# A change to a kernel

A Trainium2 kernel in raw Bass. Each change is traced through the code before it is run; then its result is given, and at the end why.

## The inputs

From the reference program:

~~~python
D_MODEL = 1024
BATCH = 1
SEQ = 512
DEPTH = 1
DEC_BATCH = 1
DEC_SEQ = 32
PAST_LEN = 1024
CHUNK = 64
N_META = 16
CONV_CH = 512
CONV_WIDTH = 31
SB_HEADS = 8
SB_HEAD_DIM = 64
SB_WIDTH = SB_HEADS * SB_HEAD_DIM
MIX_WIDTH = CONV_CH + SB_WIDTH
IN_WIDTH = 2 * CONV_CH + 3 * SB_WIDTH
Q_BLOCK = 128
N_GROUPS = 4
EXPERTS_PER_GROUP = 8
N_EXPERTS = N_GROUPS * EXPERTS_PER_GROUP
TOP_K = 2
D_EXPERT = 256
EPS = 1e-6
kernel_name = 'hymba_conformer_stickbreak_hmoe_stream'
_drawn_inputs = setup_inputs
def setup_inputs(seed: int = 0) -> dict:
    key = jax.random.key(seed)
    ks = jax.random.split(key, 24)
    f32 = jnp.float32
    nrm = lambda k, shape, s: jax.random.normal(k, shape, f32) * s
    return {
        'x_prompt': nrm(ks[0], (BATCH, SEQ, D_MODEL), 1.0),
        'x_sample': nrm(ks[1], (DEC_BATCH, DEC_SEQ, D_MODEL), 1.0),
        'cache_k': nrm(ks[2], (DEPTH, DEC_BATCH, PAST_LEN, SB_HEADS, SB_HEAD_DIM), 1.0),
        'cache_v': nrm(ks[3], (DEPTH, DEC_BATCH, PAST_LEN, SB_HEADS, SB_HEAD_DIM), 1.0),
        'cache_conv': nrm(ks[4], (DEPTH, DEC_BATCH, CONV_WIDTH - 1, CONV_CH), 0.5),
        'meta_tokens': nrm(ks[5], (N_META, D_MODEL), 1.0),
        'g_mix': 1.0 + nrm(ks[6], (DEPTH, D_MODEL), 0.02),
        'w_in': nrm(ks[7], (DEPTH, D_MODEL, IN_WIDTH), D_MODEL ** -0.5),
        'conv_w': nrm(ks[8], (DEPTH, CONV_WIDTH, CONV_CH), CONV_WIDTH ** -0.5),
        'conv_b': nrm(ks[9], (DEPTH, CONV_CH), 0.02),
        'conv_ln_g': 1.0 + nrm(ks[10], (DEPTH, CONV_CH), 0.02),
        'conv_ln_b': nrm(ks[11], (DEPTH, CONV_CH), 0.02),
        'g_sb': 1.0 + nrm(ks[12], (DEPTH, SB_WIDTH), 0.02),
        'w_out': nrm(ks[13], (DEPTH, MIX_WIDTH, D_MODEL), MIX_WIDTH ** -0.5),
        'g_ffn': 1.0 + nrm(ks[14], (DEPTH, D_MODEL), 0.02),
        'w_router_group': nrm(ks[15], (DEPTH, D_MODEL, N_GROUPS), D_MODEL ** -0.5),
        'b_router_group': nrm(ks[16], (DEPTH, N_GROUPS), 0.01),
        'w_router_expert': nrm(ks[17], (DEPTH, D_MODEL, N_EXPERTS), D_MODEL ** -0.5),
        'b_router_expert': nrm(ks[18], (DEPTH, N_EXPERTS), 0.01),
        'w_expert_in': nrm(ks[19], (DEPTH, N_EXPERTS, D_MODEL, 2 * D_EXPERT), D_MODEL ** -0.5),
        'w_expert_out': nrm(ks[20], (DEPTH, N_EXPERTS, D_EXPERT, D_MODEL), D_EXPERT ** -0.5),
        'g_final': 1.0 + nrm(ks[21], (D_MODEL,), 0.02),
    }
def setup_inputs(seed=0):
    import zlib
    import numpy as np
    out = dict(_drawn_inputs(seed))
    spreads = {}
    factors = {'conv_ln_b': 3.663,
     'g_ffn': 2.726,
     'b_router_group': 8.0,
     'b_router_expert': 4.091,
     'g_final': 2.749}
    for name, (base, spread) in spreads.items():
        noise = np.random.default_rng([zlib.crc32(name.encode()), seed]).standard_normal(out[name].shape)
        drawn = base * np.exp(spread * noise) if base else spread * noise
        out[name] = __import__('jax').numpy.asarray(drawn.astype(out[name].dtype))
    for name, factor in factors.items():
        out[name] = (out[name] * factor).astype(out[name].dtype)
    return out
~~~

## The kernel

This version passes the check below. Parts that the changes do not touch are left out, as marked.

~~~python
from contextlib import ExitStack
import concourse.bass as bass
from concourse import mybir
ALU = mybir.AluOpType
ACT = mybir.ActivationFunctionType
AX = mybir.AxisListType
F32 = mybir.dt.float32
BF16 = mybir.dt.bfloat16
I32 = mybir.dt.int32
U32 = mybir.dt.uint32
P = 128
D = 1024
KD = D // P
CC = 512
NI = CC // P
HEADS, HD = 8, 64
META, SEQ, TS, PAST = 16, 512, 32, 1024
TP = META + SEQ
S0 = TP + 16
COLS = S0 + TS
HALF = COLS // 2
ROWS = [P, P, P, P, COLS - 4 * P]
NC = len(ROWS)
TAPS = 31
HIST = TAPS - 1
UW = HIST + TP + HIST + TS
US = HIST + TP
EPS = 1e-6
NEG = -1.0e30
ZCLAMP = 30.0
NG, EPG, NE, FE = 4, 8, 32, 256
TILE = 64
NTILE = COLS // TILE
BIGF = 65536.0
PAIRS = NE // 2
RING = 3
LN_VAR, LN_ROOT = 4, 7
WSLOTS = 6
def build(nc, x_prompt, x_sample, cache_k, cache_v, cache_conv, meta, g_mix, w_in, conv_w, conv_b,
          ln_g, ln_b, g_sb, w_out, g_ffn, w_rg, b_rg, w_re, b_re, w_ei, w_eo, g_fin,
          y_p, y_s, nk_p, nv_p, ncv_p, nk_s, nv_s, ncv_s):
    with ExitStack() as ctx:
        def sb(name, shape, dt=F32):
            return ctx.enter_context(nc.sbuf_tensor(name, shape, dt))
        def sem(name):
            return ctx.enter_context(nc.semaphore(name))
        ps = ctx.enter_context(nc.psum_tensor("ps", [P, 8, 512], F32))
# ... lines 48 to 58 left out
        ident = sb("ident", [P, P])
# ... lines 60 to 68 left out
        stat_o = sb("stat_o", [P, NC * HEADS])
        nhalf = sb("nhalf", [P, 1])
        valid = sb("valid", [P, NC])
        mixt = ht
        qt = qk[:, 0:NI, :]
        kt = qk[:, NI:2 * NI, :]
        h2t = qk
# ... lines 76 to 78 left out
        def part(lo, n):
            return big[:, lo:lo + n]
# ... lines 81 to 108 left out
        wi = [t[:, 0:4096].rearrange("p (k n) -> p k n", k=KD) for t in slots]
        wo = [t[:, 4096:6144].rearrange("p (k n) -> p k n", k=2) for t in slots]
        xg = [cw[:, 1024 * b:1024 * b + 1024] for b in range(3)]
        yg = [cw[:, 3072 + 1024 * b:4096 + 1024 * b] for b in range(3)]
        rest = lowf[:, 12288:14256]
        xt = [t.rearrange("p (k t) -> p k t", k=KD) for t in (cw[:, 6144:7168], cw[:, 7168:8192], rest[:, 0:1024])]
        sil = [rest[:, 1024 + 128 * b:1152 + 128 * b].rearrange("p (k t) -> p k t", k=2) for b in range(2)]
        act2 = [rest[:, 1280 + 128 * b:1408 + 128 * b].rearrange("p (k t) -> p k t", k=2) for b in range(2)]
        tab = rest[:, 1536:1536 + 4 * PAIRS].rearrange("p (g f) -> p g f", f=4)
        idx = [rest[:, 1600 + b:1601 + b].bitcast(I32) for b in range(3)]
        oidx = [rest[:, 1604 + b:1605 + b].bitcast(I32) for b in range(3)]
        gat = [rest[:, 1608 + b:1609 + b] for b in range(3)]
        fill = cw[:, 0:576]
        def rt(lo, n):
            return cw[:, 1024 + lo:1024 + lo + n]
        lg = rt(0, NC * 36).rearrange("p (c n) -> p c n", c=NC)
# ... lines 125 to 130 left out
        io32 = rt(1792, NE)
        io4 = rt(1824, NG)
        colid = rt(1832, NC)
        bias36 = rt(1840, 36)
        gex = rt(1880, NC * NG)
        og = rt(1904, NC * NG)
        ent = [rt(1936 + 20 * b, 20).rearrange("p (c f) -> p c f", f=4) for b in range(2)]
# ... lines 138 to 141 left out
        cnt = sb("cnt", [1, NE + 1], I32)
# ... lines 143 to 147 left out
        h2_dram = nc.dram_tensor("h2_dram", (COLS, D), F32, kind="Internal").ap()
        tab_dram = nc.dram_tensor("tab_dram", (COLS * NE, 4), F32, kind="Internal").ap()
        y_dram = nc.dram_tensor("y_dram", (2 * COLS, D), F32, kind="Internal").ap()
# ... lines 151 to 159 left out
        router_loaded = sem("router_loaded")
        wi_loaded = [sem(f"wi_loaded{q}") for q in range(2 * RING)]
# ... lines 162 to 210 left out
        res_done = sem("res_done")
# ... lines 212 to 224 left out
        ent_ready = sem("ent_ready")
# ... lines 226 to 230 left out
        pe_passed = sem("pe_passed")
        pool_passed = sem("pool_passed")
        idx_ready = sem("idx_ready")
        oidx_ready = sem("oidx_ready")
        gathered = [sem(f"gathered{b}") for b in range(3)]
        xg_turned = sem("xg_turned")
        xt_ready = sem("xt_ready")
        gu_done = sem("gu_done")
        sil_ready = sem("sil_ready")
        act_ready = sem("act_ready")
        y_done = sem("y_done")
        yg_ready = sem("yg_ready")
        scattered = [sem(f"scattered{b}") for b in range(3)]
        y_loaded = [sem(f"y_loaded{c}") for c in range(NC)]
        gfn_loaded = sem("gfn_loaded")
        sum_ready = sem("sum_ready")
        ssq3_ready = sem("ssq3_ready")
# ... lines 248 to 253 left out
        N_CONST = 18
# ... lines 255 to 266 left out
        NS = len(steps)
        sums = [sum(not st["last"] for st in steps[:s + 1]) for s in range(NS)]
        unit_bank = lambda unit: 6 + unit if unit < 2 else 4 + unit % 2
        block = ctx.enter_context(nc.Block())
        def pair_loop(eng, step, tail=0):
            for g in range(RING):
                step(g, g, 0)
            rounds = (PAIRS - tail) // RING
            with eng.Fori(1, rounds) as n:
                for s in range(RING):
                    step(n * RING + s, s, n)
            for g in range(rounds * RING, PAIRS):
                step(g, g % RING, g // RING)
        def peeled(g):
            return isinstance(g, int)
        @block.sync
        def _(sp):
            xp = x_prompt[0]
            sp.dma_start(x[0:META, 0, :], meta).then_inc(x_loaded[0], 16)
# ... lines 286 to 336 left out
            sp.wait_ge(small_stored, 16 * 8)
            sp.dma_start(wrt[:, :, 0:NG], w_rg[0].rearrange("(k p) n -> p k n", p=P)).then_inc(router_loaded, 16)
            sp.dma_start(wrt[:, :, NG:], w_re[0].rearrange("(k p) n -> p k n", p=P)).then_inc(router_loaded, 16)
            sp.dma_start(gff, g_ffn[0:1].broadcast_to([P, D])).then_inc(router_loaded, 16)
            def load_pair(g, s, n):
                for half in range(2):
                    q = 2 * s + half
                    if not peeled(g) or g >= RING:
                        sp.wait_ge(y_done, g - RING + 1)
                    e = bass.ds(g * 2 + half, 1)
                    sp.dma_start(wi[q], w_ei[0, e].rearrange("a (k p) n -> p (a k) n", p=P)).then_inc(wi_loaded[q], 16)
                    sp.dma_start(wo[q], w_eo[0, e].rearrange("a (k p) n -> p (a k) n", p=P)).then_inc(wo_loaded[q], 16)
            for g in range(2):
                load_pair(g, g, 0)
            sp.wait_ge(res_done, NC)
            sp.dma_start(bias36[:, 0:NG], b_rg[0:1].broadcast_to([P, NG])).then_inc(router_loaded, 16)
            sp.dma_start(bias36[:, NG:], b_re[0:1].broadcast_to([P, NE])).then_inc(router_loaded, 16)
            for c in range(NC):
                sp.wait_ge(h2_ready, c + 1)
                sp.dma_start(h2_dram[P * c:P * c + ROWS[c], :], h2[c % 2][0:ROWS[c], :]).then_inc(h2_stored[c % 2], 16)
            sp.wait_ge(ent_ready, 1)
            sp.wait_ge(h2_stored[0], 16 * 3)
            sp.wait_ge(h2_stored[1], 16 * 2)
            load_pair(2, 2, 0)
            sp.wait_ge(tab_stored, 16 * 2 * NC)
            for half in range(2):
                sp.dma_start(tab[TILE * half:TILE * half + TILE], tab_dram[0:TILE * NE, :].rearrange(
                    "(s h g) f -> h s g f", h=2, g=PAIRS)[half]).then_inc(tab_loaded, 16)
            with sp.Fori(1, PAIRS // RING) as n:
                for s in range(RING):
                    load_pair(n * RING + s, s, n)
            for g in range(PAIRS // RING * RING, PAIRS):
                load_pair(g, g % RING, g // RING)
            sp.wait_ge(y_done, PAIRS)
            sp.dma_start(gfn, g_fin.rearrange("(a d) -> a d", a=1).broadcast_to([P, D])).then_inc(gfn_loaded, 16)
            for b in range(3):
                sp.wait_ge(scattered[b], 16 * len(range(b, PAIRS, 3)))
            for c in range(NC):
                for k, dst in enumerate((y0[c], y1[c])):
                    lo = k * COLS + P * c
                    if c < 4:
                        sp.dma_start(dst, y_dram[lo:lo + P, :]).then_inc(y_loaded[c], 16)
                    else:
                        sp.dma_start(dst[0:16, :], y_dram[lo:lo + 16, :]).then_inc(y_loaded[c], 16)
                        sp.dma_start(dst[32:64, :], y_dram[lo + 32:lo + 64, :]).then_inc(y_loaded[c], 16)
            for c in range(NC):
                sp.wait_ge(yo_ready, c + 1)
# ... lines 384 to 392 left out
        def _(pool):
            done = [0]
            def const(ins):
                done[0] += 1
                ins.then_inc(const_ready, 1)
            def settled():
                pool.wait_ge(const_ready, done[0])
# ... lines 400 to 412 left out
            def keep(t, op, mult, fill=0.0):
                const(pool.affine_select(out=t, in_=t, pattern=[[-mult, P]], compare_op=op, fill=fill,
                                         base=0, channel_multiplier=mult))
# ... lines 416 to 423 left out
            def root(t):
                roots[0] += 1
                pool.wait_ge(var_ready, roots[0])
                pool.tensor_tensor(t, t, nhalf[0:t.shape[0], :].broadcast_to(list(t.shape)), ALU.pow).then_inc(rstd_ready, 1)
# ... lines 428 to 459 left out
            for c in range(NC):
                root(stat[0:ROWS[c], 32 + c:33 + c])
            pool.wait_ge(res_done, NC)
            pool.memset(fill, BIGF).then_inc(zero_ready, 1)
            pool.iota(io32, [[1, NE]], base=0, channel_multiplier=0, allow_small_or_imprecise_dtypes=True).then_inc(zero_ready, 1)
            pool.iota(ecol, [[1, PAIRS], [PAIRS, 2]], base=0, channel_multiplier=0, allow_small_or_imprecise_dtypes=True).then_inc(zero_ready, 1)
            pool.iota(io4, [[1, NG]], base=0, channel_multiplier=0, allow_small_or_imprecise_dtypes=True).then_inc(zero_ready, 1)
            pool.iota(colid, [[P, NC]], base=0, channel_multiplier=1, allow_small_or_imprecise_dtypes=True).then_inc(zero_ready, 1)
            pool.memset(lg[:, 4, :], 0.0).then_inc(zero_ready, 1)
            pool.memset(ent[0], 0.0).then_inc(zero_ready, 1)
            pool.memset(ent[1], 0.0).then_inc(zero_ready, 1)
            pool.wait_ge(zero_ready, 1)
            pool.dma_start(tab_dram.rearrange("(p r) f -> p (r f)", p=P), fill).then_inc(tab_filled, 16)
            pool.wait_ge(tab_filled, 16)
            pool.wait_ge(ent_ready, 1)
            for k in range(2):
                for c in range(NC):
                    w = ROWS[c]
                    pool.indirect_dma_start(
                        out=tab_dram, out_offset=bass.IndirectOffsetOnAxis(ap=adr[k][0:w, c:c + 1].bitcast(U32), axis=0),
                        in_=ent[k][0:w, c, :], in_offset=None, bounds_check=COLS * NE - 1,
                        oob_is_err=False).then_inc(tab_stored, 16)
            pool.wait_ge(tab_loaded, 16 * 2)
            pool.wait_ge(h2_stored[0], 16 * 3)
            pool.wait_ge(h2_stored[1], 16 * 2)
            pool.memset(cw[:, 0:3072], 0.0).then_inc(pool_chain, 1)
            pool.wait_ge(pool_chain, 3)
            def gather(g, s, n):
                g1 = bass.ds(g, 1)
                if not peeled(g) or g >= RING:
                    pool.wait_ge(yg_ready, g - RING + 1)
                if not peeled(g) or g >= RING:
                    pool.wait_ge(xg_turned, g - RING + 1)
                pool.tensor_copy(idx[s], tab[:, g1, 0:1].rearrange("p a f -> p (a f)")).then_inc(idx_ready, 1)
                pool.tensor_copy(gat[s], tab[:, g1, 2:3].rearrange("p a f -> p (a f)")).then_inc(idx_ready, 1)
                pool.wait_ge(idx_ready, g * 2 + 2)
                pool.sem_inc(pool_passed, 1)
                pool.indirect_dma_start(
                    out=xg[s], out_offset=None, in_=h2_dram,
                    in_offset=bass.IndirectOffsetOnAxis(ap=idx[s].bitcast(U32), axis=0),
                    bounds_check=COLS - 1, oob_is_err=False).then_inc(gathered[s], 16)
            def scatter(g, s, n):
                if not peeled(g) or g >= RING:
                    pool.wait_ge(scattered[s], n * 16)
                pool.tensor_copy(oidx[s], tab[:, bass.ds(g, 1), 1:2].rearrange("p a f -> p (a f)")).then_inc(oidx_ready, 1)
                pool.wait_ge(oidx_ready, g + 1)
                pool.wait_ge(yg_ready, g + 1)
                pool.sem_inc(pool_passed, 1)
                pool.indirect_dma_start(
                    out=y_dram, out_offset=bass.IndirectOffsetOnAxis(ap=oidx[s].bitcast(U32), axis=0),
                    in_=yg[s], in_offset=None, bounds_check=2 * COLS - 1,
                    oob_is_err=False).then_inc(scattered[s], 16)
            def step(g, s, n):
                if not peeled(g) or g >= RING:
                    scatter(g - RING, s, n - 1)
                gather(g, s, n)
            pair_loop(pool, step)
            for g in range(PAIRS - RING, PAIRS):
                scatter(g, g % RING, g // RING)
            for c in range(NC):
                w = ROWS[c]
                pool.wait_ge(y_loaded[c], 32 if c < 4 else 64)
                pool.tensor_tensor(y0[c][0:w, :], y0[c][0:w, :], y1[c][0:w, :], ALU.add).then_inc(y01_ready, 1)
                if c >= 1:
# ... lines 524 to 526 left out
        def _(pe):
            pe.wait_ge(const_ready, N_CONST)
            pe.wait_ge(vec_loaded, 16 * 5)
            pe.transpose(ps[:, 4, 0:24], vecrow[0:24, :], ident[0:24, 0:24]).then_inc(small_turned, 1)
            def turn_input(c):
                w = ROWS[c]
                pe.wait_ge(h_ready, c + 1)
                if c >= 2:
                    pe.wait_ge(ht_ready, c - 1)
                pt = ps[:, 2 * (c % 2):2 * (c % 2) + 2, :].rearrange("p b (k t) -> p (b k) t", t=P)
                for k in range(KD):
                    mm = pe.transpose(pt[:, k, 0:w], h1[c % 2][0:w, P * k:P * k + P], ident[0:w, 0:w])
                mm.then_inc(h_turned, 1)
            def values(c):
                if c == 0:
                    pe.wait_ge(wv_loaded, 16)
                    pe.wait_ge(small_ready, 3)
                if c >= 2:
                    pe.wait_ge(v_ready, c - 1)
                w = ROWS[c]
                pe.wait_ge(ht_ready, c + 1)
                for k in range(KD):
                    mm = pe.matmul(ps[0:w, 4 + c % 2, :], ht[:, k, P * c:P * c + w], wv[:, k, :],
                                   start=k == 0, stop=k == KD - 1)
                mm.then_inc(v_done, 1)
# ... lines 552 to 669 left out
            def variance():
                pe.wait_ge(devsq_ready, NI)
                for half in range(2):
                    for i in range(NI):
                        mm = pe.matmul(ps[:, 4 + half, 0:HALF], nones[:, :],
                                       lnsq[:, i, HALF * half:HALF * half + HALF],
                                       start=i == 0, stop=i == NI - 1)
                mm.then_inc(var_done, 1)
# ... lines 678 to 714 left out
            def project(c):
                w = ROWS[c]
                if c >= 2:
                    pe.wait_ge(x2_ready, c - 1)
                for n in range(2):
                    for k in range(KD):
                        mm = pe.matmul(ps[0:w, 4 + 2 * (c % 2) + n, :], mixt[:, k, P * c:P * c + w],
                                       wout[:, k, 512 * n:512 * n + 512], start=k == 0, stop=k == KD - 1)
                mm.then_inc(res_done, 1)
            def turn_h2(c):
                w = ROWS[c]
                pe.wait_ge(h2_ready, c + 1)
                if c >= 1:
                    pe.wait_ge(h2t_ready, c)
                else:
                    pe.wait_ge(co_ready, 2)
                pt = ps[:, 0:2, :].rearrange("p b (k t) -> p (b k) t", t=P)
                for k in range(KD):
                    mm = pe.transpose(pt[:, k, 0:w], h2[c % 2][0:w, P * k:P * k + P], ident[0:w, 0:w])
                mm.then_inc(h2_turned, 1)
            def logits(c):
                if c == 0:
                    pe.wait_ge(router_loaded, 16 * 3)
                    pe.wait_ge(mixb_ready, NC)
                w = ROWS[c]
                pe.wait_ge(h2t_ready, c + 1)
                for k in range(KD):
                    mm = pe.matmul(ps[0:w, 2, 36 * c:36 * c + 36], h2t[:, k, P * c:P * c + w], wrt[:, k, :],
                                   start=k == 0, stop=k == KD - 1, skip_group_check=True)
                mm.then_inc(logit_done, 1)
# ... lines 745 to 764 left out
            def turn(g, s, n):
                pe.wait_ge(gathered[s], n * 16 + 16)
                if not peeled(g) or g >= 1:
                    pe.wait_ge(xt_ready, g)
                for k in range(KD):
                    mm = pe.transpose(ps[:, k // 4, P * (k % 4):P * (k % 4) + P], xg[s][:, P * k:P * k + P], ident[:, :])
                mm.then_inc(xg_turned, 1)
            def gate_up(g, s, n, half):
# ... lines 773 to 778 left out
                for m in range(4):
                    for k in range(KD):
                        mm = pe.matmul(ps[:, 2 + half, TILE * m:TILE * m + TILE], wi[q][:, k, P * m:P * m + P],
                                       xt[s][:, k, TILE * half:TILE * half + TILE],
                                       start=k == 0, stop=k == KD - 1, skip_group_check=True)
                mm.then_inc(gu_done, 1)
            def down(g, s, n):
                for half in range(2):
                    pe.wait_ge(wo_loaded[2 * s + half], n * 16 + 16)
                pe.wait_ge(act_ready, g * 2 + 2)
                if not peeled(g) or g >= 1:
                    pe.wait_ge(yg_ready, g)
                for m in range(2):
                    for k in range(2):
                        for half in range(2):
                            mm = pe.matmul(ps[TILE * half:TILE * half + TILE, 4 + m, :], act2[half][:, k, :],
                                           wo[2 * s + half][:, k, 512 * m:512 * m + 512], start=k == 0, stop=k == 1,
                                           skip_group_check=True)
                mm.then_inc(y_done, 1)
            def step(g, s, n):
                if not (peeled(g) and g == PAIRS - 1):
                    turn(g + 1, (s + 1) % RING, n if s + 1 < RING else n + 1)
                gate_up(g, s, n, 0)
                if not (peeled(g) and g == 0):
                    down(g - 1, (s - 1) % RING, n if s > 0 else n - 1)
                gate_up(g, s, n, 1)
            pe.wait_ge(ent_ready, 1)
            turn(0, 0, 0)
            pair_loop(pe, step, tail=1)
            down(PAIRS - 1, (PAIRS - 1) % RING, (PAIRS - 1) // RING)
        @block.scalar
        def _(act):
            def square_sum(out, src, acc):
                return act.activation(out, src, ACT.Square, accum_out=acc)
            def sumsq_input(c):
                w = ROWS[c]
                act.wait_ge(x_loaded[c], 32 if c in (0, 4) else 16)
                if c >= 1:
                    act.wait_ge(ssq_ready, c)
                square_sum(sq1[0:w, :], x[0:w, c, :], stat[0:w, c:c + 1]).then_inc(ssq_ready, 1)
            def copy_v(c):
                w = ROWS[c]
                act.wait_ge(v_done, c + 1)
                act.copy(v[0:w, c, :], ps[0:w, 4 + c % 2, :]).then_inc(v_ready, 1)
# ... lines 823 to 837 left out
            for i in range(NI):
                act.wait_ge(proj_done, 9 + 2 * i)
                act.activation(kt[:, i, :].rearrange("p (a t) -> p a t", a=2), ps[:, 0:2, 0:HALF], ACT.Copy).then_inc(qk_done, 1)
                act.wait_ge(proj_done, 10 + 2 * i)
                act.activation(qt[:, i, :].rearrange("p (a t) -> p a t", a=2), ps[:, 2:4, 0:HALF], ACT.Copy,
# ... lines 843 to 847 left out
            def weights(s):
                st = steps[s]
                (r0, r1), n = st["rows"], st["n"]
                act.wait_ge(zr_ready, s + 1)
                if s >= 3:
                    act.wait_ge(av_done, s - 2)
                act.activation(wt[s % 3][r0:r1, 0:n], ps[r0:r1, s % 4, 0:n], ACT.Exp).then_inc(w_ready, 1)
# ... lines 855 to 888 left out
            def copy_h2t(c):
                w = ROWS[c]
                act.wait_ge(h2_turned, c + 1)
                act.copy(h2t[:, :, P * c:P * c + w],
                         ps[:, 0:2, :].rearrange("p b (k t) -> p (b k) t", t=P)[:, :, 0:w]).then_inc(h2t_ready, 1)
# ... lines 894 to 907 left out
            def silu(g, half):
                act.wait_ge(gu_done, g * 2 + half + 1)
                if not peeled(g) or g >= 1:
                    act.wait_ge(act_ready, g * 2 + half - 1)
                act.activation(sil[half], ps[:, 2 + half, 0:2 * TILE].rearrange("p (k t) -> p k t", k=2),
                               ACT.Silu).then_inc(sil_ready, 1)
            def gated_rows(g, s, n):
                act.wait_ge(y_done, g + 1)
                if not peeled(g) or g >= RING:
                    act.wait_ge(scattered[s], n * 16)
                act.activation(yg[s].rearrange("p (m n) -> p m n", m=2), ps[:, 4:6, :],
                               ACT.Copy, scale=gat[s]).then_inc(yg_ready, 1)
            def step(g, s, n):
                silu(g, 0)
                if not (peeled(g) and g == 0):
                    gated_rows(g - 1, (s - 1) % RING, n if s > 0 else n - 1)
                silu(g, 1)
            pair_loop(act, step, tail=1)
            gated_rows(PAIRS - 1, (PAIRS - 1) % RING, (PAIRS - 1) // RING)
            for c in range(NC):
                w = ROWS[c]
                act.wait_ge(sum_ready, c + 1)
                if c >= 1:
# ... lines 931 to 933 left out
        def _(dve):
            chain = [0]
            rooted = [0]
            def halves(t):
                return t.rearrange("p (a t) -> p a t", a=2)
            def link(ins):
                chain[0] += 1
                ins.then_inc(dve_chain, 1)
                dve.wait_ge(dve_chain, chain[0])
            def rstd(dst, src, scale):
                dve.tensor_scalar(dst, src, scale, EPS, ALU.mult, ALU.add).then_inc(var_ready, 1)
                rooted[0] += 1
                dve.wait_ge(rstd_ready, rooted[0])
            def scale_input(c):
                w = ROWS[c]
                dve.wait_ge(ssq_ready, c + 1)
                rstd(stat[0:w, 24 + c:25 + c], stat[0:w, c:c + 1], 1.0 / D)
                if c >= 2:
                    dve.wait_ge(h_turned, c - 1)
                dve.tensor_scalar(h1[c % 2][0:w, :], x[0:w, c, :], stat[0:w, 24 + c:25 + c], None,
                                  ALU.mult).then_inc(h_ready, 1)
            def copy_ht(c):
                w = ROWS[c]
                dve.wait_ge(h_turned, c + 1)
                pt = ps[:, 2 * (c % 2):2 * (c % 2) + 2, :].rearrange("p b (k t) -> p (b k) t", t=P)
                dve.tensor_tensor(ht[:, :, P * c:P * c + w], pt[:, :, 0:w],
                                  vt[:, 0:KD].unsqueeze(2).broadcast_to([P, KD, w]), ALU.mult).then_inc(ht_ready, 1)
            scale_input(0)
            scale_input(1)
# ... lines 963 to 967 left out
            CW = UW - HIST
            def tap(i, j):
                if j == 0:
                    link(dve.tensor_scalar(conv[:, i, :], u[:, i, 0:CW], cwt[:, i, 0:1], None, ALU.mult))
                else:
                    link(dve.scalar_tensor_tensor(conv[:, i, :], u[:, i, j:j + CW], cwt[:, i, j:j + 1],
                                                  conv[:, i, :], ALU.mult, ALU.add))
                if j == TAPS - 1:
                    for dst, src in ((yc[:, i, 0:TP], conv[:, i, 0:TP]), (yc[:, i, S0:COLS], conv[:, i, US:US + TS])):
                        dve.tensor_scalar(dst, src, vt[:, 8 + i:9 + i], None, ALU.add).then_inc(yc_ready, 1)
# ... lines 978 to 989 left out
            def deviations():
                dve.wait_ge(mean_done, 1)
                dve.wait_ge(yc_ready, 2 * NI)
                for i in range(NI):
                    dve.scalar_tensor_tensor(halves(yc[:, i, :]), ps[:, 4:6, 0:HALF], 1.0 / CC,
                                             halves(yc[:, i, :]), ALU.mult, ALU.add).then_inc(dev_ready, 1)
            def variances():
                dve.wait_ge(var_done, 1)
                dve.tensor_scalar(halves(lnv), ps[:, 4:6, 0:HALF], -1.0 / CC, EPS, ALU.mult, ALU.add).then_inc(lnv_ready, 1)
            def layer_norm():
                dve.wait_ge(lnr_done, 1)
                dve.wait_ge(lnv_ready, 1)
                link(dve.tensor_tensor(lnt, lnr, lnr, ALU.mult))
                link(dve.tensor_tensor(lnt, lnt, lnv, ALU.mult))
                link(dve.tensor_scalar(lnt, lnt, -0.5, 1.5, ALU.mult, ALU.add))
                link(dve.tensor_tensor(lnr, lnr, lnt, ALU.mult))
                dve.wait_ge(dev_ready, NI)
                for i in range(NI):
                    dve.tensor_tensor(yc[:, i, :], yc[:, i, :], lnr, ALU.mult).then_inc(norm_ready, 1)
            def clamp(s):
                st = steps[s]
                (r0, r1), n = st["rows"], st["n"]
                dve.wait_ge(z_ready, s + 1)
                if s >= 3:
                    dve.wait_ge(el_ready, s - 2)
                dve.tensor_scalar(za[s % 3][r0:r1, 0:n], ps[r0:r1, s % 4, 0:n], ZCLAMP, None, ALU.min).then_inc(zc_ready, 1)
            def softplus(s):
                st = steps[s]
                (r0, r1), n = st["rows"], st["n"]
                dve.wait_ge(l_done, s + 1)
                if s >= 3:
                    dve.wait_ge(zr_ready, s - 2)
                    dve.wait_ge(cs_ready, sums[s - 3])
                dve.tensor_tensor(el[s % 3][r0:r1, 0:n], ps[r0:r1, s % 4, 0:n], za[s % 3][r0:r1, 0:n],
                                  ALU.max).then_inc(el_ready, 1)
# ... lines 1025 to 1065 left out
            for c in range(NC):
                w = ROWS[c]
                dve.wait_ge(o_turned, c + 1)
                dve.tensor_tensor(mixt[:, NI:2 * NI, P * c:P * c + w],
                                  ps[:, 2 + c % 2, :].rearrange("p (i t) -> p i t", i=NI)[:, :, 0:w],
                                  vt[:, 20:24].unsqueeze(2).broadcast_to([P, NI, w]), ALU.mult).then_inc(mixb_ready, 1)
            dve.wait_ge(router_loaded, 16 * 3)
            for c in range(NC):
                w = ROWS[c]
                dve.wait_ge(res_done, c + 1)
                dve.tensor_tensor(x[0:w, c, :].rearrange("p (a n) -> p a n", a=2), x[0:w, c, :].rearrange("p (a n) -> p a n", a=2),
                                  ps[0:w, 4 + 2 * (c % 2):6 + 2 * (c % 2), :], ALU.add).then_inc(x2_ready, 1)
# ... lines 1078 to 1084 left out
            def v5(k):
                return sm[:, 5 * k:5 * k + 5]
            def wide(t, n):
                return t.unsqueeze(2).broadcast_to([P, NC, n])
            def over(t, n):
                return t.unsqueeze(1).broadcast_to([P, NC, n])
            def c3(t):
                return t.rearrange("p (c n) -> p c n", c=NC)
            gmax, gsum, m1, m2, esum, e2, first, t0, t1, pg, p1, p2 = (v5(k) for k in range(12))
            dve.wait_ge(router_loaded, 16 * 5)
            dve.wait_ge(zero_ready, 8)
            dve.wait_ge(logit_done, NC)
# ... lines 1097 to 1101 left out
            link(dve.tensor_reduce(gmax, lgg, AX.X, ALU.max))
            dve.tensor_tensor(c3(gex), lgg, wide(gmax, NG), ALU.subtract).then_inc(gsub_ready, 1)
            def first_of(dst, src, top, iota, n, scratch):
                link(dve.tensor_tensor(c3(scratch), src, wide(top, n), ALU.is_equal))
                link(dve.scalar_tensor_tensor(c3(scratch), c3(scratch), -1000.0, over(iota, n), ALU.mult, ALU.add))
                link(dve.tensor_reduce(first, c3(scratch), AX.X, ALU.min))
                link(dve.tensor_tensor(c3(dst), c3(scratch), wide(first, n), ALU.is_equal))
# ... lines 1109 to 1152 left out
            link(dve.tensor_copy(cnt[:, 0:NE], ps[0:1, 3, NE * NC:NE * NC + NE]))
            dve.tensor_copy(cnt[:, NE:NE + 1], sm[0:1, 100:101]).then_inc(ent_ready, 1)
            def copy_xt(g, s):
                dve.wait_ge(xg_turned, g + 1)
                if not peeled(g) or g >= RING:
                    dve.wait_ge(gu_done, (g - RING) * 2 + 2)
                dve.tensor_copy(xt[s], ps[:, 0:2, :].rearrange("p b (k t) -> p (b k) t", t=P)).then_inc(xt_ready, 1)
            def gate_times_up(g, half):
                dve.wait_ge(sil_ready, g * 2 + half + 1)
                if not peeled(g) or g >= 1:
                    dve.wait_ge(y_done, g)
                dve.tensor_tensor(act2[half], sil[half], ps[:, 2 + half, 2 * TILE:4 * TILE].rearrange("p (k t) -> p k t", k=2),
                                  ALU.mult).then_inc(act_ready, 1)
            def step(g, s, n):
                if not (peeled(g) and g == PAIRS - 1):
                    copy_xt(g + 1, (s + 1) % RING)
                for half in range(2):
                    gate_times_up(g, half)
            dve.wait_ge(tab_loaded, 32)
            copy_xt(0, 0)
            pair_loop(dve, step, tail=1)
            def add_experts(c):
                w = ROWS[c]
                dve.wait_ge(y01_ready, c + 1)
                dve.tensor_tensor(x[0:w, c, :], x[0:w, c, :], y0[c][0:w, :], ALU.add).then_inc(sum_ready, 1)
            def norm_out(c):
                w = ROWS[c]
                dve.wait_ge(ssq3_ready, c + 1)
                rstd(stat[0:w, 40 + c:41 + c], stat[0:w, 16 + c:17 + c], 1.0 / D)
                dve.scalar_tensor_tensor(yo[c][0:w, :], x[0:w, c, :], stat[0:w, 40 + c:41 + c], gfn[0:w, :],
                                         ALU.mult, ALU.mult).then_inc(yo_ready, 1)
# ... lines 1184 to 1189 left out
_INS = ['x_prompt', 'x_sample', 'cache_k', 'cache_v', 'cache_conv', 'meta_tokens', 'g_mix', 'w_in',
        'conv_w', 'conv_b', 'conv_ln_g', 'conv_ln_b', 'g_sb', 'w_out', 'g_ffn', 'w_router_group',
        'b_router_group', 'w_router_expert', 'b_router_expert', 'w_expert_in', 'w_expert_out', 'g_final']
_OUTS = [(1, SEQ, D), (1, TS, D), (1, 1, TP, HEADS, HD), (1, 1, TP, HEADS, HD), (1, 1, HIST, CC),
         (1, 1, TS, HEADS, HD), (1, 1, TS, HEADS, HD), (1, 1, HIST, CC)]
def kernel(**inputs):
# ... lines 1196 to 1201 left out
    for name in _INS:
        a = _np.ascontiguousarray(inputs[name])
        arrays[f"in_{name}"] = a
        args.append(nc.dram_tensor(f"in_{name}", a.shape, _mybir.dt.from_np(a.dtype), kind="ExternalInput").ap())
    for i, shape in enumerate(_OUTS):
        args.append(nc.dram_tensor(f"out_{i}", shape, _mybir.dt.float32, kind="ExternalOutput").ap())
# ... lines 1208 to 1211 left out
~~~

## The check

Each version is built for the chip and then run in the instruction-level simulator with its race detector on. The run must end, and the outputs must be finite and agree with the reference within bounds. A version can fail by a data race, a semaphore race, a deadlock, NaN or inf, wrong values, a read of memory that it has not written, or a refusal by the build. The simulator fills memory that was never written with NaN and refuses most reads of bytes that still belong to an earlier tile.

## Change 1, to the kernel above

~~~diff
--- before.py
+++ after.py
@@ -35,6 +35,7 @@
 PAIRS = NE // 2
 RING = 3
 LN_VAR, LN_ROOT = 4, 7
+LAG = 5
 WSLOTS = 6
 def build(nc, x_prompt, x_sample, cache_k, cache_v, cache_conv, meta, g_mix, w_in, conv_w, conv_b,
           ln_g, ln_b, g_sb, w_out, g_ffn, w_rg, b_rg, w_re, b_re, w_ei, w_eo, g_fin,
@@ -69,6 +70,7 @@
         stat_o = sb("stat_o", [P, NC * HEADS])
         nhalf = sb("nhalf", [P, 1])
         valid = sb("valid", [P, NC])
+        bias36 = sb("bias36", [P, NG + NE])
         mixt = ht
         qt = qk[:, 0:NI, :]
         kt = qk[:, NI:2 * NI, :]
@@ -118,6 +120,7 @@
         idx = [rest[:, 1600 + b:1601 + b].bitcast(I32) for b in range(3)]
         oidx = [rest[:, 1604 + b:1605 + b].bitcast(I32) for b in range(3)]
         gat = [rest[:, 1608 + b:1609 + b] for b in range(3)]
+        more_tab = rest[0:TILE, 1612:1616]
         fill = cw[:, 0:576]
         def rt(lo, n):
             return cw[:, 1024 + lo:1024 + lo + n]
@@ -131,7 +134,6 @@
         io32 = rt(1792, NE)
         io4 = rt(1824, NG)
         colid = rt(1832, NC)
-        bias36 = rt(1840, 36)
         gex = rt(1880, NC * NG)
         og = rt(1904, NC * NG)
         ent = [rt(1936 + 20 * b, 20).rearrange("p (c f) -> p c f", f=4) for b in range(2)]
@@ -231,6 +233,7 @@
         pe_passed = sem("pe_passed")
         pool_passed = sem("pool_passed")
         idx_ready = sem("idx_ready")
+        gat_ready = sem("gat_ready")
         oidx_ready = sem("oidx_ready")
         gathered = [sem(f"gathered{b}") for b in range(3)]
         xg_turned = sem("xg_turned")
@@ -241,6 +244,19 @@
         y_done = sem("y_done")
         yg_ready = sem("yg_ready")
         scattered = [sem(f"scattered{b}") for b in range(3)]
+        more_free = sem("more_free")
+        more_loaded = sem("more_loaded")
+        more_idx = sem("more_idx")
+        more_gathered = sem("more_gathered")
+        more_turned = sem("more_turned")
+        more_xt = sem("more_xt")
+        more_gu = sem("more_gu")
+        more_sil = sem("more_sil")
+        more_act = sem("more_act")
+        more_rows = sem("more_rows")
+        more_scaled = sem("more_scaled")
+        more_scattered = sem("more_scattered")
+        experts_done = sem("experts_done")
         y_loaded = [sem(f"y_loaded{c}") for c in range(NC)]
         gfn_loaded = sem("gfn_loaded")
         sum_ready = sem("sum_ready")
@@ -279,6 +295,19 @@
                 step(g, g % RING, g // RING)
         def peeled(g):
             return isinstance(g, int)
+        def each_further_tile(eng, tile):
+            eng.wait_ge(ent_ready, 1)
+            most = eng.value_load(cnt[0:1, NE:NE + 1], min_val=0, max_val=COLS)
+            with eng.If(most > TILE):
+                n = eng.alloc_register("tiles")
+                eng.reg_mov(n, 0)
+                with eng.Fori(0, NE) as e:
+                    tokens = eng.value_load(cnt[0:1, bass.ds(e, 1)], min_val=0, max_val=COLS)
+                    with eng.If(tokens > TILE):
+                        tiles = eng.snap((tokens + (TILE - 1)) // TILE, min_val=2, max_val=NTILE)
+                        with eng.Fori(1, tiles) as t:
+                            tile(eng.snap(n, min_val=0, max_val=2 * NTILE), e, t)
+                            eng.reg_add(n, n, 1)
         @block.sync
         def _(sp):
             xp = x_prompt[0]
@@ -338,39 +367,64 @@
             sp.dma_start(wrt[:, :, 0:NG], w_rg[0].rearrange("(k p) n -> p k n", p=P)).then_inc(router_loaded, 16)
             sp.dma_start(wrt[:, :, NG:], w_re[0].rearrange("(k p) n -> p k n", p=P)).then_inc(router_loaded, 16)
             sp.dma_start(gff, g_ffn[0:1].broadcast_to([P, D])).then_inc(router_loaded, 16)
-            def load_pair(g, s, n):
+            sp.dma_start(bias36[:, 0:NG], b_rg[0:1].broadcast_to([P, NG])).then_inc(router_loaded, 16)
+            sp.dma_start(bias36[:, NG:], b_re[0:1].broadcast_to([P, NE])).then_inc(router_loaded, 16)
+            def load_wi(g, s, half):
+                q = 2 * s + half
+                if not peeled(g) or g >= RING:
+                    sp.wait_ge(gu_done, (g - RING) * 2 + half + 1)
+                e = bass.ds(g * 2 + half, 1)
+                sp.dma_start(wi[q], w_ei[0, e].rearrange("a (k p) n -> p (a k) n", p=P)).then_inc(wi_loaded[q], 16)
+            def load_wo(g, s):
+                if not peeled(g) or g >= RING:
+                    sp.wait_ge(y_done, g - RING + 1)
                 for half in range(2):
                     q = 2 * s + half
-                    if not peeled(g) or g >= RING:
-                        sp.wait_ge(y_done, g - RING + 1)
                     e = bass.ds(g * 2 + half, 1)
-                    sp.dma_start(wi[q], w_ei[0, e].rearrange("a (k p) n -> p (a k) n", p=P)).then_inc(wi_loaded[q], 16)
                     sp.dma_start(wo[q], w_eo[0, e].rearrange("a (k p) n -> p (a k) n", p=P)).then_inc(wo_loaded[q], 16)
-            for g in range(2):
-                load_pair(g, g, 0)
-            sp.wait_ge(res_done, NC)
-            sp.dma_start(bias36[:, 0:NG], b_rg[0:1].broadcast_to([P, NG])).then_inc(router_loaded, 16)
-            sp.dma_start(bias36[:, NG:], b_re[0:1].broadcast_to([P, NE])).then_inc(router_loaded, 16)
+            load_wi(0, 0, 0)
+            load_wi(0, 0, 1)
             for c in range(NC):
                 sp.wait_ge(h2_ready, c + 1)
                 sp.dma_start(h2_dram[P * c:P * c + ROWS[c], :], h2[c % 2][0:ROWS[c], :]).then_inc(h2_stored[c % 2], 16)
+                if c == 0:
+                    load_wo(0, 0)
+                elif c < 3:
+                    load_wi(1, 1, c - 1)
+                elif c == 3:
+                    load_wo(1, 1)
             sp.wait_ge(ent_ready, 1)
             sp.wait_ge(h2_stored[0], 16 * 3)
             sp.wait_ge(h2_stored[1], 16 * 2)
-            load_pair(2, 2, 0)
             sp.wait_ge(tab_stored, 16 * 2 * NC)
             for half in range(2):
                 sp.dma_start(tab[TILE * half:TILE * half + TILE], tab_dram[0:TILE * NE, :].rearrange(
                     "(s h g) f -> h s g f", h=2, g=PAIRS)[half]).then_inc(tab_loaded, 16)
-            with sp.Fori(1, PAIRS // RING) as n:
+            sp.wait_ge(gathered[1], 16)
+            load_wi(2, 2, 0)
+            load_wi(2, 2, 1)
+            def step(g, s):
+                load_wi(g, s, 0)
+                load_wo(g - 1, (s - 1) % RING)
+                load_wi(g, s, 1)
+            for g in range(RING, 2 * RING):
+                step(g, g % RING)
+            with sp.Fori(2, PAIRS // RING) as n:
                 for s in range(RING):
-                    load_pair(n * RING + s, s, n)
+                    step(n * RING + s, s)
             for g in range(PAIRS // RING * RING, PAIRS):
-                load_pair(g, g % RING, g // RING)
-            sp.wait_ge(y_done, PAIRS)
+                step(g, g % RING)
+            load_wo(PAIRS - 1, (PAIRS - 1) % RING)
+            def more(n, e, t):
+                sp.wait_ge(more_free, n + 1)
+                sp.dma_start(more_tab, tab_dram[bass.ds(t * (TILE * NE), TILE * NE), :].rearrange(
+                    "(s m) f -> s m f", m=NE)[:, bass.ds((e % 2) * PAIRS + e // 2, 1), :].rearrange(
+                    "s m f -> s (m f)")).then_inc(more_loaded, 16)
+                sp.dma_start(wi[0], w_ei[0, bass.ds(e, 1)].rearrange("a (k p) n -> p (a k) n", p=P)).then_inc(more_loaded, 16)
+                sp.dma_start(wo[0], w_eo[0, bass.ds(e, 1)].rearrange("a (k p) n -> p (a k) n", p=P)).then_inc(more_loaded, 16)
+            each_further_tile(sp, more)
+            sp.wait_ge(experts_done, 1)
             sp.dma_start(gfn, g_fin.rearrange("(a d) -> a d", a=1).broadcast_to([P, D])).then_inc(gfn_loaded, 16)
-            for b in range(3):
-                sp.wait_ge(scattered[b], 16 * len(range(b, PAIRS, 3)))
             for c in range(NC):
                 for k, dst in enumerate((y0[c], y1[c])):
                     lo = k * COLS + P * c
@@ -484,20 +538,20 @@
             pool.wait_ge(h2_stored[1], 16 * 2)
             pool.memset(cw[:, 0:3072], 0.0).then_inc(pool_chain, 1)
             pool.wait_ge(pool_chain, 3)
-            def gather(g, s, n):
-                g1 = bass.ds(g, 1)
-                if not peeled(g) or g >= RING:
-                    pool.wait_ge(yg_ready, g - RING + 1)
+            def gather(g, s):
                 if not peeled(g) or g >= RING:
                     pool.wait_ge(xg_turned, g - RING + 1)
-                pool.tensor_copy(idx[s], tab[:, g1, 0:1].rearrange("p a f -> p (a f)")).then_inc(idx_ready, 1)
-                pool.tensor_copy(gat[s], tab[:, g1, 2:3].rearrange("p a f -> p (a f)")).then_inc(idx_ready, 1)
-                pool.wait_ge(idx_ready, g * 2 + 2)
+                pool.tensor_copy(idx[s], tab[:, bass.ds(g, 1), 0:1].rearrange("p a f -> p (a f)")).then_inc(idx_ready, 1)
+                pool.wait_ge(idx_ready, g + 1)
                 pool.sem_inc(pool_passed, 1)
                 pool.indirect_dma_start(
                     out=xg[s], out_offset=None, in_=h2_dram,
                     in_offset=bass.IndirectOffsetOnAxis(ap=idx[s].bitcast(U32), axis=0),
                     bounds_check=COLS - 1, oob_is_err=False).then_inc(gathered[s], 16)
+            def gates(g, s):
+                if not peeled(g) or g >= RING:
+                    pool.wait_ge(yg_ready, g - RING + 1)
+                pool.tensor_copy(gat[s], tab[:, bass.ds(g, 1), 2:3].rearrange("p a f -> p (a f)")).then_inc(gat_ready, 1)
             def scatter(g, s, n):
                 if not peeled(g) or g >= RING:
                     pool.wait_ge(scattered[s], n * 16)
@@ -510,12 +564,48 @@
                     in_=yg[s], in_offset=None, bounds_check=2 * COLS - 1,
                     oob_is_err=False).then_inc(scattered[s], 16)
             def step(g, s, n):
-                if not peeled(g) or g >= RING:
-                    scatter(g - RING, s, n - 1)
-                gather(g, s, n)
-            pair_loop(pool, step)
-            for g in range(PAIRS - RING, PAIRS):
+                gather(g, s)
+                gates(g - LAG + RING, (s - LAG) % RING)
+                scatter(g - LAG, (s - LAG) % RING, n - 2 if s < LAG - RING else n - 1)
+            for g in range(RING):
+                gather(g, g)
+                gates(g, g)
+            for g in range(RING, LAG):
+                gather(g, g % RING)
+            for g in range(LAG, 3 * RING):
+                step(g, g % RING, g // RING)
+            with pool.Fori(3, PAIRS // RING) as n:
+                for s in range(RING):
+                    step(n * RING + s, s, n)
+            for g in range(PAIRS // RING * RING, PAIRS):
+                step(g, g % RING, g // RING)
+            for g in range(PAIRS - LAG, PAIRS):
+                if g + RING < PAIRS:
+                    gates(g + RING, g % RING)
                 scatter(g, g % RING, g // RING)
+            for b in range(3):
+                pool.wait_ge(scattered[b], 16 * len(range(b, PAIRS, 3)))
+            def more(n, e, t):
+                pool.wait_ge(more_loaded, n * 48 + 48)
+                pool.tensor_copy(idx[0][0:TILE], more_tab[:, 0:1]).then_inc(more_idx, 1)
+                pool.tensor_copy(oidx[0][0:TILE], more_tab[:, 1:2]).then_inc(more_idx, 1)
+                pool.wait_ge(more_idx, n * 2 + 2)
+                pool.sem_inc(pool_passed, 1)
+                pool.indirect_dma_start(
+                    out=xg[0][0:TILE], out_offset=None, in_=h2_dram,
+                    in_offset=bass.IndirectOffsetOnAxis(ap=idx[0][0:TILE].bitcast(U32), axis=0),
+                    bounds_check=COLS - 1, oob_is_err=False).then_inc(more_gathered, 16)
+                pool.wait_ge(more_scaled, n + 1)
+                pool.sem_inc(pool_passed, 1)
+                pool.indirect_dma_start(
+                    out=y_dram, out_offset=bass.IndirectOffsetOnAxis(ap=oidx[0][0:TILE].bitcast(U32), axis=0),
+                    in_=yg[0][0:TILE], in_offset=None, bounds_check=2 * COLS - 1,
+                    oob_is_err=False).then_inc(more_scattered, 16)
+                pool.wait_ge(more_scattered, n * 16 + 16)
+                pool.sem_inc(more_free, 1)
+            pool.sem_inc(more_free, 1)
+            each_further_tile(pool, more)
+            pool.sem_inc(experts_done, 1)
             for c in range(NC):
                 w = ROWS[c]
                 pool.wait_ge(y_loaded[c], 32 if c < 4 else 64)
@@ -806,6 +896,28 @@
             turn(0, 0, 0)
             pair_loop(pe, step, tail=1)
             down(PAIRS - 1, (PAIRS - 1) % RING, (PAIRS - 1) // RING)
+            def more(n, e, t):
+                pe.wait_ge(more_gathered, n * 16 + 16)
+                pe.sem_inc(pe_passed, 1)
+                for k in range(KD):
+                    mm = pe.transpose(ps[:, k // 4, P * (k % 4):P * (k % 4) + TILE], xg[0][0:TILE, P * k:P * k + P],
+                                      ident[0:TILE, 0:TILE])
+                mm.then_inc(more_turned, 1)
+                pe.wait_ge(more_xt, n + 1)
+                pe.sem_inc(pe_passed, 1)
+                for m in range(4):
+                    for k in range(KD):
+                        mm = pe.matmul(ps[:, 2, TILE * m:TILE * m + TILE], wi[0][:, k, P * m:P * m + P],
+                                       xt[0][:, k, 0:TILE], start=k == 0, stop=k == KD - 1, skip_group_check=True)
+                mm.then_inc(more_gu, 1)
+                pe.wait_ge(more_act, n + 1)
+                pe.sem_inc(pe_passed, 1)
+                for m in range(2):
+                    for k in range(2):
+                        mm = pe.matmul(ps[0:TILE, 4 + m, :], act2[0][:, k, :], wo[0][:, k, 512 * m:512 * m + 512],
+                                       start=k == 0, stop=k == 1)
+                mm.then_inc(more_rows, 1)
+            each_further_tile(pe, more)
         @block.scalar
         def _(act):
             def square_sum(out, src, acc):
@@ -913,6 +1025,7 @@
                                ACT.Silu).then_inc(sil_ready, 1)
             def gated_rows(g, s, n):
                 act.wait_ge(y_done, g + 1)
+                act.wait_ge(gat_ready, g + 1)
                 if not peeled(g) or g >= RING:
                     act.wait_ge(scattered[s], n * 16)
                 act.activation(yg[s].rearrange("p (m n) -> p m n", m=2), ps[:, 4:6, :],
@@ -924,6 +1037,13 @@
                 silu(g, 1)
             pair_loop(act, step, tail=1)
             gated_rows(PAIRS - 1, (PAIRS - 1) % RING, (PAIRS - 1) // RING)
+            def more(n, e, t):
+                act.wait_ge(more_gu, n + 1)
+                act.activation(sil[0], ps[:, 2, 0:2 * TILE].rearrange("p (k t) -> p k t", k=2), ACT.Silu).then_inc(more_sil, 1)
+                act.wait_ge(more_rows, n + 1)
+                act.activation(yg[0][0:TILE].rearrange("p (m n) -> p m n", m=2), ps[0:TILE, 4:6, :], ACT.Copy,
+                               scale=more_tab[:, 2:3]).then_inc(more_scaled, 1)
+            each_further_tile(act, more)
             for c in range(NC):
                 w = ROWS[c]
                 act.wait_ge(sum_ready, c + 1)
@@ -1171,6 +1291,13 @@
             dve.wait_ge(tab_loaded, 32)
             copy_xt(0, 0)
             pair_loop(dve, step, tail=1)
+            def more(n, e, t):
+                dve.wait_ge(more_turned, n + 1)
+                dve.tensor_copy(xt[0][:, :, 0:TILE], ps[:, 0:2, :].rearrange("p b (k t) -> p (b k) t", t=P)[:, :, 0:TILE]).then_inc(more_xt, 1)
+                dve.wait_ge(more_sil, n + 1)
+                dve.tensor_tensor(act2[0], sil[0], ps[:, 2, 2 * TILE:4 * TILE].rearrange("p (k t) -> p k t", k=2),
+                                  ALU.mult).then_inc(more_act, 1)
+            each_further_tile(dve, more)
             def add_experts(c):
                 w = ROWS[c]
                 dve.wait_ge(y01_ready, c + 1)
~~~

### Trace

1. Hunks in order.
   - `LAG = 5`.
   - `bias36` leaves `cw` (`rt(1840, 36)`) and becomes its own [128, 36] tensor of 144 bytes per partition.
   - `more_tab` takes `rest[0:TILE, 1612:1616]`.
   - `gat_ready`, twelve `more_*` semaphores and `experts_done` are added, with a helper `each_further_tile`.
   - SP: the two bias DMAs move up beside the three router loads. `load_pair` splits into `load_wi` and `load_wo`. A `more` body is added, and the final wait becomes `experts_done`.
   - Pool: gather, gates and scatter run at a lag of 5, followed by `more`.
   - PE, ACT and DVE each get `more`; `gated_rows` also waits on `gat_ready`.

2. Pool lag arithmetic, with PAIRS = 16. The prologue runs gather 0..2 with gates 0..2, then gather 3 and 4.
   - At g=5 (s=2, n=1): gather 5 waits `xg_turned` 3, gates(3, 0) waits `yg_ready` 1, and scatter(0, 0, 0) follows.
   - At g=6 (s=0, n=2): scatter(1, 1, 0), since s < 2 gives n-2.
   - At g=8 (s=2, n=2): scatter(3, 0, 1), which waits `scattered[0]` 16.
   - At g=15 (s=0, n=5): gates(13, 1) and scatter(10, 1, 3), which waits 48.
   - The tail g=11..15 adds gates 14 and 15 and scatters 11..15.

   Every index and slot appears once and agrees with g % 3.

3. Can the lag deadlock? Gather 8 needs `turn(5)`, the first thing in PE step 4. Scatter 3 needs `yg_ready` 4, whose `down(3)` comes later in that same PE step and does not need a later gather. `gated_rows(6)` waits for scatter 3, issued in Pool step 8. PE step 5 opens with `turn(6)`, whose gather was issued in Pool step 6. The chain advances.

4. Weight rings.
   - `load_wi(3, 0, 0)` waits `gu_done` 1, meaning `gate_up(0, half 0)` has read `wi[0]`. `load_wi(3, 0, 1)` waits 2.
   - `load_wo(2, 2)` has no wait and is a first load. `load_wo(3, 0)` waits `y_done` 1, meaning `down(0)` has finished with `wo[0]` and `wo[1]`.
   - At the end, `load_wi(15, 0, 1)` waits `gu_done` 26, the second half of pair 12. `load_wo(15, 0)` waits `y_done` 13, `down(12)`.

   PE step g runs gate_up half 0, down(g-1), gate_up half 1, matching SP's issue order, so SP does not block a load that PE needs earlier. The waits inside `gate_up` are partly left out; nothing here depends on guessing them.

5. `gat` split: does ACT read `gat[s]` before it is written? `act.wait_ge(gat_ready, g + 1)` orders it, and `gates(g)` waits `yg_ready` g-2, so the old factor has been consumed. `idx[s]` is rewritten only after `xg_turned` g-2, which implies the earlier gather landed. Both hold.

6. Extra tiles. Pool first waits for every `scattered[b]`, then increments `more_free`. SP waits `more_free` n+1 before loading `more_tab`, `wi[0]` and `wo[0]`, three DMAs of 16 each. Pool waits n*48+48, the full sum, with none of the next trip in flight because `more_free` comes after `more_scattered`. The gather, transpose, copy, matmul, silu, product, down and scale form one chain through separate semaphores. Banks 0-1, 2 and 4-5 are each passed from PE to one reader after a completion increment. The ACT write of `sil[0]` on the next trip follows `more_gu`, hence an earlier completed scatter. No fault appears in this body.

7. The moved bias DMAs. Writers of `router_loaded`: two DMAs into `wrt`, one into `gff`, and two into `bias36`, 16 each, 80 in all. Waiters, unchanged: DVE `dve.wait_ge(router_loaded, 16 * 3)` before the residual loop, PE `pe.wait_ge(router_loaded, 16 * 3)` in `logits(0)`, and DVE `dve.wait_ge(router_loaded, 16 * 5)` later.

   Before the change, `sp.wait_ge(res_done, NC)` stood ahead of the bias DMAs. `project(c)` for c >= 2 waits `x2_ready`, which DVE raises only after its wait for 48. So `res_done` = 5 implied that the first three loads had landed, and 48 could come only from those three.

   After the change that wait is gone. All five DMAs are issued back to back, with `small_stored` waited only before the first.

8. Can 48 now be reached with `wrt` or `gff` still in flight? Each DMA adds 16 in separate +1 steps from up to 16 engines. The Trainium skill's "DMA: Bandwidth & Descriptors" page states that completion is not FIFO per issuing engine, and that DMAs sharing a semaphore can let a wait pass on another's increments. The bias DMAs carry 16 and 128 bytes per partition, while `gff` carries 4096 bytes per partition. For example, `wrt` 16 + 16 and 16 from one bias make 48 while `gff` has not landed. The same sum can leave part of `wrt` out.

9. Does another line order the reads? DVE's wait for 80 comes only in the routing part, after `logit_done` NC, so it covers neither the PE reads of `wrt` in `logits` nor any use of `gff` to form `h2` ahead of it. The lines between the residual add and routing are left out, but the diff does not alter them. PE's `mixb_ready` and `h2t_ready` waits come from DVE and ACT; the printed lines tie those to `router_loaded` only through the same ambiguous 48. Nothing printed closes it.

10. The moved `bias36` itself: its new tensor has no former owner, and DVE's wait for 80 covers the read. Its removal from `cw` harms nothing else.

11. Weighing: the rings, the lag and the extra tiles close. The wait for 48 on `router_loaded` can now be met by increments of five unordered DMAs, on every schedule that issues them together, and it is met before any expert code. The forecast is a semaphore race; a data race on `wrt` or `gff` is the same fault seen from memory.

Verdict before the run: it fails with a semaphore race (chance of passing: 11 in 100).

### Result

The version failed with a semaphore race.

~~~text
SemaphoreRace: DVE (I-4620) waits for semaphore $118 router_loaded >= 48, which can be met by SP (I-129) (incremented it to 16), SP (I-130) (incremented it to 32), SP (I-131) (incremented it to 48) and also by SP (I-131) (incremented it to 48), SP (I-132) (incremented it to 64), SP (I-133) (incremented it to 80): on hardware the wait may pass after either.
~~~

## Trying a fix

Step 8 found it: I-4620 is likely DVE's first `router_loaded` wait, for 48; I-129 to I-131 match the `wrt` and `gff` loads, I-132 and I-133 the bias loads. SP must hold the bias loads until 48, which also covers PE's wait and needs no extra semaphore.

~~~diff
--- before.py
+++ after.py
@@ -368,4 +368,5 @@
             sp.dma_start(wrt[:, :, NG:], w_re[0].rearrange("(k p) n -> p k n", p=P)).then_inc(router_loaded, 16)
             sp.dma_start(gff, g_ffn[0:1].broadcast_to([P, D])).then_inc(router_loaded, 16)
+            sp.wait_ge(router_loaded, 16 * 3)
             sp.dma_start(bias36[:, 0:NG], b_rg[0:1].broadcast_to([P, NG])).then_inc(router_loaded, 16)
             sp.dma_start(bias36[:, NG:], b_re[0:1].broadcast_to([P, NE])).then_inc(router_loaded, 16)
~~~

Both bias increments now come after the three increments that make 48, so DVE's and PE's waits cannot count them; 80 remains the full sum. SP's wait needs only loads already issued, so it adds no deadlock. No memory or semaphore is added. The remaining risk is a second fault in the lag, the early weight loads or the extra tiles, partly resting on left-out lines. Chance of passing: 82 in 100.

The patched version passed the check.

The passing run confirms that holding both bias loads behind 48 removes the semaphore race; it was in the simulator, not on a chip. This cures the fault: neither partial wait can count a bias increment. It gives up issuing all five loads back to back and holds SP's following weight loads until the first three land. A separate semaphore for the biases would also do. The try marks only the match of I-4620 as likely; its matches of I-129 to I-133 are inferred too, from the order of SP's loads and the counts in the message.

## Why change 1 failed

The Trainium skill's "DMA: Bandwidth & Descriptors" decides it: completion is not FIFO per issuing engine, and DMAs in flight on one semaphore can fill one another's count. Before the change, `sp.wait_ge(res_done, NC)` kept the bias loads behind the `x2_ready` that follows DVE's wait for 48. By that page a chip could be harmed too: `wrt` or `gff` could be read before landing (not run).

The trace in hindsight. The forecast was right, and steps 7 and 8 decided it. Step 9 has two false details. "after `logit_done` NC" reverses the order: `dve.wait_ge(router_loaded, 16 * 5)` stands before `dve.wait_ge(logit_done, NC)`. It also ties `mixb_ready` to `router_loaded` "only through the same ambiguous 48"; DVE raises `mixb_ready` before its wait for 48, so that signal carries no such tie. Step 6 is false in saying that bank 2 passes to one reader: ACT reads columns 0 to 127 of it for `sil[0]`, and DVE reads columns 128 to 255 after `more_sil`, so the two reads are ordered. None of these details changes the finding. Step 9's link to `h2t_ready` rested partly on left-out lines, since no printed line raises `h2_ready`. The message confirms a DVE wait and does not name PE's wait for 48. The failing run left steps 2 to 6 untested; the patched version keeps the code they trace, and its pass agrees with their findings, though nothing printed shows that any expert had more than `TILE` tokens, without which the body in step 6 does not run.

To carry over. When DMAs that share a semaphore are moved earlier or a wait between them is removed, recheck each partial threshold on that semaphore: it is sound only if later increments are ordered after the wait, or after the increments that the wait counts.
